# A change to a kernel

A Trainium2 kernel in Tile for eight cores. Each change is traced through the code before it is run; then its result is given, and at the end why.

## The inputs

From the reference program:

~~~python
D_MODEL = 1024
BATCH = 1
SEQ = 512
DEPTH = 2
GRID_W = 64
CTX_LEN = 256
HG_WIDTH = D_MODEL // 2
HG_HEADS = HG_WIDTH // 128
HG_DK = HG_WIDTH // HG_HEADS
HG_DV = HG_DK
ML_WIDTH = D_MODEL - HG_WIDTH
ML_HEADS = 4
ML_DK = ML_WIDTH // ML_HEADS // 2
ML_DV = ML_WIDTH // ML_HEADS
ML_CONV = 3
MIX_WIDTH = HG_WIDTH + ML_WIDTH
PROJ_DIM = 5 * HG_WIDTH + 2 * ML_HEADS * ML_DK + 2 * ML_WIDTH + 4 * ML_HEADS
CHUNK = 64
D_FF = 2816
N_EXPERTS = 8
TOP_K = 2
D_EXPERT = D_FF // TOP_K
DEEPNORM_ALPHA = (2 * DEPTH) ** 0.25
DEEPNORM_BETA = (8 * DEPTH) ** -0.25
LN_EPS = 1e-5
RMS_EPS = 1e-6
kernel_name = "hgrn2_mlstm_hybrid_dit_moe"
_drawn_inputs = setup_float32
def setup_float32(seed: int = 0) -> dict:
    key = jax.random.key(0)
    ks = jax.random.split(key, 24)
    nrm = jax.random.normal
    f32 = jnp.float32
    n_dense = (DEPTH + 1) // 2
    n_moe = DEPTH // 2
    d_in = D_MODEL ** -0.5
    ig_b = 0.1 * nrm(ks[10], (DEPTH, 2, 1, ML_HEADS), f32)
    fg_b = jnp.linspace(3.0, 6.0, ML_HEADS, dtype=f32) + 0.1 * nrm(ks[11], (DEPTH, 2, 1, ML_HEADS), f32)
    return {
        "x": nrm(ks[0], (BATCH, SEQ, D_MODEL), f32),
        "c": nrm(ks[1], (BATCH, D_MODEL), f32),
        "ctx": nrm(ks[2], (BATCH, CTX_LEN, D_MODEL), f32),
        "c_ctx": nrm(ks[3], (D_MODEL,), f32),
        "w_ada": 0.5 * d_in * nrm(ks[4], (DEPTH, D_MODEL, 6 * D_MODEL), f32),
        "b_ada": 0.02 * nrm(ks[5], (DEPTH, 6 * D_MODEL), f32),
        "w_in": d_in * nrm(ks[6], (DEPTH, D_MODEL, PROJ_DIM), f32),
        "ml_conv_w": (ML_CONV ** -0.5) * nrm(ks[7], (DEPTH, ML_CONV, 2 * ML_HEADS * ML_DK), f32),
        "ml_conv_b": 0.02 * nrm(ks[8], (DEPTH, 2 * ML_HEADS * ML_DK), f32),
        "hg_lower_bound": 0.1 * nrm(ks[9], (DEPTH, 2, HG_WIDTH), f32),
        "ml_gate_bias": jnp.concatenate([ig_b, fg_b], axis=2),
        "hg_norm": 1.0 + 0.05 * nrm(ks[12], (DEPTH, HG_HEADS, HG_DV), f32),
        "ml_norm": 1.0 + 0.05 * nrm(ks[13], (DEPTH, ML_HEADS, ML_DV), f32),
        "w_out": DEEPNORM_BETA * (MIX_WIDTH ** -0.5) * nrm(ks[14], (DEPTH, MIX_WIDTH, D_MODEL), f32),
        "ln_g": 1.0 + 0.05 * nrm(ks[15], (DEPTH, 2, D_MODEL), f32),
        "ln_b": 0.02 * nrm(ks[16], (DEPTH, 2, D_MODEL), f32),
        "ffn_w_gate_up": d_in * nrm(ks[17], (n_dense, D_MODEL, 2 * D_FF), f32),
        "ffn_w_down": DEEPNORM_BETA * (D_FF ** -0.5) * nrm(ks[18], (n_dense, D_FF, D_MODEL), f32),
        "router_w": d_in * nrm(ks[19], (n_moe, D_MODEL, N_EXPERTS), f32),
        "router_b": 0.01 * nrm(ks[20], (n_moe, N_EXPERTS), f32),
        "moe_w_gate_up": d_in * nrm(ks[21], (n_moe, N_EXPERTS, D_MODEL, 2 * D_EXPERT), f32),
        "moe_w_down": DEEPNORM_BETA * (D_EXPERT ** -0.5) * nrm(ks[22], (n_moe, N_EXPERTS, D_EXPERT, D_MODEL), f32),
    }
def setup_float32(seed=0):
    import zlib
    import numpy as np
    out = dict(_drawn_inputs(seed))
    spreads = {}
    factors = {'ctx': 6.237,
     'c_ctx': 4.363,
     'b_ada': 4.366,
     'ml_conv_b': 8.0,
     'hg_lower_bound': 23.779,
     'hg_norm': 8.0,
     'ml_norm': 8.0,
     'router_b': 47.431}
    for name, (base, spread) in spreads.items():
        noise = np.random.default_rng([zlib.crc32(name.encode()), seed]).standard_normal(out[name].shape)
        drawn = base * np.exp(spread * noise) if base else spread * noise
        out[name] = __import__('jax').numpy.asarray(drawn.astype(out[name].dtype))
    for name, factor in factors.items():
        out[name] = (out[name] * factor).astype(out[name].dtype)
    return out
def setup_inputs():
    return {k: jnp.asarray(v).astype(jnp.bfloat16) for k, v in setup_float32(0).items()}
~~~

## The kernel

This version passes the check below. Parts that the changes do not touch are left out, as marked.

~~~python
import contextlib
import ml_dtypes
import numpy as np
import concourse.bass as bass
import concourse.tile as tile
from concourse import mybir
F32 = mybir.dt.float32
BF = mybir.dt.bfloat16
U8 = mybir.dt.uint8
ALU = mybir.AluOpType
AF = mybir.ActivationFunctionType
RG = [list(range(8))]
ALPHA = 4.0 ** 0.25
LN_EPS = 1e-5
RMS_EPS = 1e-6
T = 768
LN32 = float(np.log(32.0))
MASKED = (1, 2, 4, 8)
SCAN = (
    """
ms K K2 f F pp:1 O z q c:0 qu:1 qk:1 ku:2 proj:2:0 w:0 l0:0 l0:1 qu:2 mg:0 ku:3
proj:2:1:0 qk:2 w:1 cv:0
lm:1 proj:2:1:1 qu:3 w:2 mg:1 D ku:4
lm:2 p:0 qk:3 qu:4 mg:2 cm:0 v:0 cv:1 ku:5 O2:1
lm:3 p:5 c:1 qk:4 qu:5 v:1 p:1 mg:3 cs:0 vc:0 cm:1 ku:6 O2:0
# ... lines 26 to 33 stand in the diff
proj:2:1:0 qk:2 w:1 cv:0
lm:1 proj:2:1:1 qu:3 w:2 mg:1  ku:4
lm:2 p:0 qk:3 qu:4 mg:2 cm:0 v:0 cv:1 ku:5
lm:3 p:5 c:1 qk:4 qu:5 v:1 p:1 mg:3 cs:0 vc:0 cm:1 ku:6
# ... lines 38 to 45 stand in the diff
    mybir.EngineType.PE,
    mybir.EngineType.Activation,
    mybir.EngineType.DVE,
    mybir.EngineType.Pool,
    mybir.EngineType.SP,
}
DIRECT = (16, 32, 64)
def input_shard_spec():
    return {
        "w_ada": (None, None, ("core_a", "core_b", "hbm")),
        "b_ada": (None, ("core_a", "core_b", "hbm")),
        "hg_lower_bound": (None, "hbm", ("core_a", "core_b")),
        "ml_gate_bias": (None, "hbm", None, ("core_a", "core_b")),
        "moe_w_gate_up": (None, ("core_a", "core_b", "hbm"), None, None),
        "moe_w_down": (None, ("core_a", "core_b", "hbm"), None, None),
    }
def _consts(nc):
    eye = np.eye(128, dtype=np.float32)
    own = np.zeros((128, 128), np.float32)
    part = 0
    for nts in ((0, 1), (2, 3, 4, 5)):
        for ab in range(2):
            for nt in nts:
                for q in range(8):
                    own[part, 16 * nt + 8 * ab + (7 - q if ab else q)] = 1.0
# ... lines 71 to 79 left out
    fixed = np.stack([eye, own], 1).astype(ml_dtypes.bfloat16)
# ... lines 81 to 108 left out
def kernel(tc, ins, outs):
# ... lines 110 to 119 left out
    with es:
        P1 = es.enter_context(tc.tile_pool(name="consts", bufs=1))
        W = es.enter_context(tc.tile_pool(name="weights", bufs=1))
        FW = es.enter_context(tc.tile_pool(name="ffnw", bufs=7))
        A = es.enter_context(tc.tile_pool(name="acts", bufs=1))
        PS = es.enter_context(tc.tile_pool(name="psum", bufs=1, space=bass.MemoryType.PSUM))
        def ps(name):
            return PS.tile([128, 512], F32, name=name, tag="ps", bufs=4)
        def lv(name):
            return PS.tile([128, 512], F32, name=name, tag="lv", bufs=4)
        V, S, G, TE, SP = nc.vector, nc.scalar, nc.gpsimd, nc.tensor, nc.sync
# ... lines 131 to 137 left out
        def busy(n, w, p=None):
            p = lv("busy") if p is None else p
            for _ in range(n):
                mm(p[:, 0:w], onesb[:], onesb[:, 0:1].to_broadcast([128, w]), True, True)
        def vcopy(o, i):
            V.tensor_copy(o, i)
        def scopy(o, i):
            S.activation(o, i, AF.Copy)
# ... lines 146 to 161 left out
        S.dma_start(out=pm4[:], in_=c_perm[bass.ds(d, 1), :, :, :].rearrange("o p x f -> (o p) x f"))
        perms, idb, ownp = (pm4[:, 0, :], pm4[:, 1, :]), fx[:, 0, :], fx[:, 1, :]
        vrB = P1.tile([90, 128], BF, name="vrB")
        G.dma_start(out=vrB[0:32, :], in_=ins["ln_g"][:, :, :].rearrange("l i (k p) -> (l i k) p", p=128))
        G.dma_start(out=vrB[32:64, :], in_=ins["ln_b"][:, :, :].rearrange("l i (k p) -> (l i k) p", p=128))
        G.dma_start(out=vrB[64:72, :], in_=ins["hg_norm"][:, :, :].rearrange("l h p -> (l h) p"))
        G.dma_start(out=vrB[72:80, :], in_=ins["ml_norm"][:, :, :].rearrange("l h p -> (l h) p"))
        G.dma_start(out=vrB[80:82, :], in_=ins["hg_lower_bound"][:, 0, :])
        cw = ins["ml_conv_w"][:, :, :].rearrange("l t (s c) -> (l t) s c", s=2)
        cb = ins["ml_conv_b"][:, :].rearrange("l (s c) -> l s c", s=2)
        G.dma_start(out=vrB[82:88, :].rearrange("r (s c) -> r s c", s=2), in_=cw[:, :, bass.ds(64 * h, 64)])
        G.dma_start(out=vrB[88:90, :].rearrange("r (s c) -> r s c", s=2), in_=cb[:, :, bass.ds(64 * h, 64)])
        ds2 = P1.tile([128, 2], F32, name="ds2")
        G.dma_start(out=ds2[:], in_=c_dsel[bass.ds(d, 1), :, :].rearrange("o p f -> (o p) f"))
# ... lines 176 to 179 left out
        def load_a(l, after=None):
# ... lines 181 to 184 left out
            SP.dma_start(out=wA[:, :, 0, :], in_=w[:, :, bass.ds(512 + 512 * d + 128 * h, 128)])
            return wA, wV
        def load_b(l, wA, wV, after=None):
# ... lines 188 to 190 left out
            SP.dma_start(out=wA[:, :, 1, :], in_=w[:, :, bass.ds(128 * h, 128)])
            for g in range(2):
                SP.dma_start(
                    out=wV[:, :, 256 + g : 257 + g],
                    in_=w[:, :, bass.ds(3584 + 8 * d + h + 4 * g, 1)],
                    allow_slow_non_contiguous=True,
                )
            SP.dma_start(out=wA[:, :, 2, 0:64], in_=w[:, :, bass.ds(2560 + 64 * h, 64)])
            SP.dma_start(out=wA[:, :, 2, 64:128], in_=w[:, :, bass.ds(2816 + 64 * h, 64)])
            SP.dma_start(out=wV[:, :, 0:128], in_=w[:, :, bass.ds(1536 + 128 * h, 128)])
            SP.dma_start(out=wV[:, :, 128:256], in_=w[:, :, bass.ds(3072 + 128 * h, 128)])
        def load_g(l, after=None):
# ... lines 203 to 209 left out
        def load_o(l):
            wO = [chunk("woc")[:, 0:4096].rearrange("p (k n) -> p k n", k=4) for _ in range(2)]
# ... lines 212 to 217 left out
        def load_ffn(c, after=None):
# ... lines 219 to 232 left out
        def warm(func, src):
            dm = A.tile([1, 1], F32, name="dm", tag="dm", bufs=4)
            S.activation(dm[:], src, func, bias=epsc[0:1, 0:1], scale=0.0)
        warm(AF.Tanh, epsc[0:1, 0:1])
        vcA = P1.tile([128, 28], F32, name="vcA")
        pva = ps("pva")
        mm(pva[:, 0:28], vrA[:], idb[0:28, 0:28], True, True)
        V.tensor_copy(vcA[:], pva[:, 0:28])
        sg = P1.tile([128, 16], F32, name="sg")
        S.activation(sg[:], pva[:, 0:16], AF.Tanh, scale=0.5)
        V.tensor_scalar(sg[:], sg[:], 0.5, 0.5, ALU.mult, ALU.add)
        cond = P1.tile([128, 8, 2], BF, name="cond")
        V.tensor_tensor(
            cond[:].rearrange("p k c -> p c k"),
            vcA[:, 0:16].rearrange("p (c k) -> p c k", c=2),
            sg[:].rearrange("p (c k) -> p c k", c=2),
            ALU.mult,
        )
        modc = [P1.tile([128, 2, 48], F32, name=f"modc{l}") for l in range(2)]
        malls = [P1.tile([128, 8, 12], F32, name=f"mall{l}") for l in range(2)]
        def mods_send(l):
            pm = ps("pm")
            wv = wada[l][:].rearrange("p (k n) -> p k n", k=8)
# ... lines 256 to 261 stand in the diff
                pm[:, 0:12].rearrange("p (g c) -> p g c", c=2),
                vcA[:, 16 + 6 * l : 22 + 6 * l].unsqueeze(2).to_broadcast([128, 6, 2]),
                ALU.add,
            )
            return mown
        def mods_recv(l):
            V.tensor_copy(
                modc[l][:].rearrange("p c (r t) -> p c r t", r=8),
                malls[l][:].rearrange("p r (t c) -> p c r t", c=2),
# ... lines 271 to 277 stand in the diff
            lwa = load_a(0, mrow0[0:1, 0:1])
            cc.wait_inc(recv, inc, acquire=[malls[0][:]])
        cf = P1.tile([128, 385], F32, name="cf")
        G.dma_start(out=cf[:], in_=c_f32[:, :])
        idf, upper, negm = cf[:, 0:128], cf[:, 128:256], cf[:, 256:384]
        mk = P1.tile([128, 6, 128], U8, name="mk")
        G.dma_start(out=mk[:], in_=c_mask[:, :, :])
        load_b(0, *lwa, malls[0][0:1, 0, 0:1])
        xo = A.tile([96, 1024], BF, name="xo", tag="xo")
        row = 0
        for name, nt in (("ctx", 2), ("x", 4)):
            for off in (8 * pid, (7 - pid) * 8 + 64):
                G.dma_start(
                    out=xo[row : row + 8 * nt, :],
                    in_=ins[name][0].rearrange("(t r) f -> t r f", t=nt)[:, bass.ds(off, 8), :],
                )
                row += 8 * nt
        wG = load_g(0)
        selt = P1.tile([128, 8], F32, name="selt")
        rb = P1.tile([128, 8], BF, name="rb")
        rw = P1.tile([128, 8, 8], BF, name="rw")
        wada.append(chunk("wada1"))
# ... lines 300 to 302 left out
        SP.dma_start(out=selt[:], in_=c_sel[bass.ds(pid, 1), :, :].rearrange("o e f -> (o e) f"))
# ... lines 304 to 311 left out
        hT = A.tile([128, 8, T], BF, name="hT", tag="hT")
        mods_recv(0)
        gbf = P1.tile([128, 2, 2], F32, name="gbf")
        vc = P1.tile([128, 90], F32, name="vc")
# ... lines 316 to 324 left out
        def column_consts():
            pvc = lv("pvc")
            mm(pvc[:, 0:90], vrB[:], idb[0:90, 0:90], True, True)
            V.tensor_copy(vc[:], pvc[:, 0:90])
            V.tensor_copy(gbf[:], gb[:])
            V.tensor_sub(oml1[:], vc[:, 80:81], vc[:, 81:82])
        def tap_consts():
            tv = vc[:, 82:88].rearrange("p (l t) -> p l t", l=2)
            V.tensor_scalar_mul(tapc[:], tv, ds2[:, 0:1])
            V.scalar_tensor_tensor(tapt[:], tv[:, :, ::-1], ds2[:, 1:2], tapc[:], ALU.mult, ALU.add)
            G.tensor_sub(su6[:], upper[0:6, 0:6], idf[0:6, 0:6])
        su6 = P1.tile([6, 6], F32, name="su6")
        def late_consts():
# ... lines 338 to 340 left out
            G.tensor_scalar(oml1[:], oml1[:], 0.5, 0.5, ALU.mult, ALU.add)
            for x, (m_, a_) in enumerate(((-0.25, 0.0), (0.25, 0.0), (0.5, 0.0), (-0.5, 1.0))):
                G.tensor_scalar(kfc[:, 1, x : x + 1], oml1[:], m_, a_, ALU.mult, ALU.add)
            G.tensor_scalar_mul(hnorm[:], vc[:, 64:80], 0.5)
        xrt = A.tile([128, 8, 96], F32, name="xres", tag="xres", bufs=2)
# ... lines 346 to 353 left out
        def own_mod(c):
# ... lines 355 to 358 left out
            G.tensor_tensor(ho0[:, :, a:b], tv, mbc(0, c, 0, 0, 8, b - a), ALU.add)
        def lncol(l, i):
            o = (l * 2 + i) * 8
            return vc[:, o : o + 8], vc[:, 32 + o : 40 + o]
        gpr = {}
        def fold(l, i, l2, m_shift, m_scale):
# ... lines 365 to 372 left out
            G.tensor_tensor(t[:, :, 1, :], t[:, :, 1, :], modc[l2][:, :, 8 * m_shift : 8 * m_shift + 8], ALU.add)
            gpr[l, i] = t
        def layer_norm(xr, pv, l, m, i, nctx, ntok):
# ... lines 376 to 379 left out
            for half in range(2):
# ... lines 381 to 387 left out
                V.scalar_tensor_tensor(uv, xr[:, k0:k1, 0:ntok], ALPHA, uv, ALU.mult, ALU.add)
# ... lines 389 to 427 left out
        def modulated(nt, l, i, nctx, ntok, dt, tag):
# ... lines 429 to 432 left out
            if nctx:
                tmc = A.tile([128, 8, 32], F32, name="tmc", tag="ktok")
                G.tensor_tensor(tmc[:], nt[:, :, 0:nctx], cols(1, 0, 0, 8, nctx), ALU.mult)
                G.tensor_tensor(hm[:, :, 0:nctx], tmc[:], cols(1, 1, 0, 8, nctx), ALU.add)
            nx = ntok - nctx
            tmp = A.tile([128, 5, 64], F32, name="hmt", tag="sq", bufs=2)
            V.tensor_tensor(tmp[:], nt[:, 0:5, nctx:ntok], cols(0, 0, 0, 5, nx), ALU.mult)
            V.tensor_tensor(hm[:, 0:5, nctx:ntok], tmp[:], cols(0, 1, 0, 5, nx), ALU.add)
# ... lines 441 to 449 left out
        def affine(nt, l, i, ntok):
            x2 = A.tile([128, 8, 96], F32, name="x2", tag="xres", bufs=2)
# ... lines 452 to 454 left out
            G.tensor_tensor(xv, xv, b.unsqueeze(2).to_broadcast([128, 8, ntok]), ALU.add)
            return x2
        xg = None
        for l in range(2):
# ... lines 459 to 465 left out
            GM = ((0, 3), (3, 6)) if l == 0 else ((2, 4), (4, 6))
            if l == 1:
                hT = A.tile([128, 8, T], BF, name="hT", tag="hT")
# ... lines 469 to 472 left out
            def turn(k, part):
                a, b = ((0, 2), (2, 6))[part]
                p = ph[k, part] = (ps if part else lv)("ph")
                for lt in range(a, b):
                    nat = pick(lt, 1 - lt if lt < 2 else 7 - lt)
                    src, f0 = (xg[k // 4], 128 * (k % 4)) if l else (xt, 128 * k)
                    lh = src[:, bass.ds(nat, 1), f0 : f0 + 128].rearrange("p o f -> p (o f)")
                    mm(p[:, 128 * (lt - a) : 128 * (lt - a) + 128], lh, perms[l], True, True)
            def settle(k, part):
                a, b = ((0, 256), (256, T))[part]
                o, i = hT[:, k, a:b], ph[k, part][:, 0 : b - a]
                on_v = (k + part) % 2
                if l:
                    (vcopy if on_v else scopy)(o, i)
                elif on_v:
                    V.tensor_scalar(o, i, mcol(0, 1 - part, 1, k), mcol(0, 1 - part, 0, k), ALU.mult, ALU.add)
                else:
                    S.activation(o, i, AF.Identity, bias=mcol(0, 1 - part, 0, k), scale=mcol(0, 1 - part, 1, k))
            def first_proj(k):
                for i in range(2):
                    mm(sh["p", 0, i][:, 0:384], wA[:, k, 0, :], hT[:, k, 384 * i : 384 * i + 384], k == 0, k == 7)
# ... lines 494 to 503 left out
            for k in range(8):
                settle(k, 0)
                settle(k, 1)
                if k < 5:
                    turn(k + 3, 0)
                    turn(k + 3, 1)
                if k:
                    first_proj(k - 1)
            first_proj(7)
            scr = A.tile([128, 3072], F32, name="scr", tag="xt")
            Qf, Kf, f1, sgq = (scr[:, 768 * x : 768 * x + 768] for x in range(4))
            QB = [A.tile([128, T], BF, name=f"QB{x}", tag=f"QB{x}") for x in range(2)]
            KB = [A.tile([128, T], BF, name=f"KB{x}", tag=f"KB{x}") for x in range(3)]
            at = A.tile([128, 6, 128], BF, name="at", tag="at")
            vt = A.tile([128, 6, 257], BF, name="vt", tag="vt")
            gz = A.tile([128, 6, 2], F32, name="gz", tag="gz")
            mneg = A.tile([128, T], F32, name="mneg", tag="t3c")
            mdt = A.tile([128, T], F32, name="mdt", tag="mdt")
            g6 = A.tile([128, 8, 6], F32, name="g6", tag="g6")
            ab, lf, cs, Bc, ac, nac, fl, ngi = (g6[:, x, :] for x in range(8))
            zb = A.tile([128, T], BF, name="zb", tag="t3a")
            zs = A.tile([128, T], F32, name="zs", tag="t3b")
# ... lines 526 to 532 stand in the diff
            stb = A.tile([128, 5, 128], BF, name="stb", tag="stb")
            sts = [A.tile([128, 128], F32, name=f"st{x}", tag=f"st{x}") for x in range(2)]
            sv = snd[:].rearrange("p s (y t a q) -> p s y t a q", y=2, t=nto, a=2)
            c0 = 128 * lt0
            def clear():
                G.memset(KB[1][:], 0.0)
                G.memset(KB[2][:], 0.0)
                G.memset(at[:], 0.0)
                G.memset(vt[:, :, 256:257], 1.0)
            def ship(p, y, ga, gb_, engs):
                pv4 = p[:, 0 : 128 * (gb_ - ga)].rearrange("p (t s q) -> p s t q", s=16, q=8)
                o = sv[:, :, y, ga - lt0 : gb_ - lt0]
                engs[0](o[:, :, :, 0, :], pv4[:, 0:8])
                engs[1](o[:, :, :, 1, :], pv4[:, ::-1, :, ::-1][:, 0:8])
            def proj(j, i, part=None):
                a, b = 128 * GA[i][0], 128 * GA[i][1]
                if not part:
                    sh["p", j, i] = ps("pj")
                p = sh["p", j, i]
                for k in range(8) if part is None else range(4 * part, 4 * part + 4):
                    mm(p[:, 0 : b - a], wA[:, k, j, :], hT[:, k, a:b], k == 0, k == 7)
            def proj_both(j):
                for i in range(2):
                    sh["p", j, i] = ps("pj")
                for k in range(8):
                    for i in range(2):
                        a, b = seg(i)
                        mm(sh["p", j, i][:, 0 : b - a], wA[:, k, j, :], hT[:, k, a:b], k == 0, k == 7)
            def seg(i):
                return 128 * GA[i][0], 128 * GA[i][1]
            def feat_f():
# ... lines 564 to 566 left out
                for i in range(2):
                    a, b = seg(i)
                    V.tensor_scalar(Kf[:, a:b], sgq[:, a:b], kfc[:, l, 0:1], kfc[:, l, 1:2], ALU.mult, ALU.add)
                    S.activation(KB[0][:, a:b], Kf[:, a:b], AF.Copy)
                    V.tensor_scalar(f1[:, a:b], sgq[:, a:b], kfc[:, l, 2:3], kfc[:, l, 3:4], ALU.mult, ALU.add)
            def feat_q():
                sqs = []
                for i in range(2):
                    sq = A.tile([128, 384], F32, name="sq", tag="sq", bufs=2)
                    S.activation(sq[:], sh["p", 1, i][:, 0:384], AF.Tanh, scale=0.5)
                    sqs.append(sq)
                for i in range(2):
                    a, b = seg(i)
                    V.scalar_tensor_tensor(Qf[:, a:b], sqs[i][:], 1.0, sh["p", 1, i][:, 0:384], ALU.add, ALU.mult)
                    S.activation(QB[0][:, a:b], Qf[:, a:b], AF.Copy)
            def fprod():
                fts = [f1]
                for x in range(7):
                    nb = T >> (x + 1)
                    fv = fts[-1][:, 0 : 2 * nb].rearrange("p (b two) -> p b two", two=2)
                    fn = A.tile([128, nb], F32, name=f"ft{x}", tag=f"ft{x}")
                    (V if x == 0 else G).tensor_tensor(fn[:], fv[:, :, 0], fv[:, :, 1], ALU.mult)
                    fts.append(fn)
                sh["ft"] = fts
            def halves(t, hh, half, start):
                return t[:, start:T].rearrange("p (b two e) -> p b two e", two=2, e=hh)[:, :, half, :]
            def qupd(x):
                if x == 1:
                    V.tensor_tensor(Qf[:, c0:T], Qf[:, c0:T], f1[:, c0:T], ALU.mult)
                    return
                hh = 1 << (x - 2)
                nb = T // (2 * hh)
                fv = sh["ft"][x - 2][:, 0 : 2 * nb].rearrange("p (b two) -> p b two", two=2)
# ... lines 600 to 602 left out
            def qcst(x):
                qb = QB[x % 2]
                if x == 1:
                    S.activation(qb[:, c0:T], Qf[:, c0:T], AF.Copy)
# ... lines 607 to 611 left out
            def kstep(x):
                hh = 1 << (x - 2)
                nb = T // (2 * hh)
                fv = sh["ft"][x - 2][:, 0 : 2 * nb].rearrange("p (b two) -> p b two", two=2)
                kv = halves(Kf, hh, 0, 0)
                G.tensor_tensor(kv, kv, fv[:, :, 1].unsqueeze(2).to_broadcast([128, nb, hh]), ALU.mult)
# ... lines 618 to 623 left out
            def qcast():
                G.tensor_copy(QB[0][:, c0:T], Qf[:, c0:T])
            def idle():
                busy(6, 512)
            def first_mm(g):
                if g == 0:
                    sh["pl", 0] = [lv("pl") for _ in GO]
# ... lines 631 to 633 left out
                (ga, gb_), pl = GO[n], sh["pl", 0][n]
                for lt in range(ga, gb_):
                    o, t0 = 128 * (lt - ga), 128 * lt
                    mm(pl[:, o : o + 128], KB[0][:, t0 : t0 + 128], QB[0][:, t0 : t0 + 128], True, True)
            def levelmm(x):
# ... lines 639 to 641 left out
                if not direct or hh == DIRECT[0]:
                    sh["pl", x] = [lv("pl") for _ in GO]
                tiles = sh["pl", 5 if direct else x]
                for (ga, gb_), pl in zip(GO, tiles):
                    for lt in range(ga, gb_):
                        o, t0 = 128 * (lt - ga), 128 * lt
# ... lines 648 to 658 left out
            def merge(x):
                for (ga, gb_), pl in zip(GO, sh["pl", x]):
                    n = gb_ - ga
                    V.copy_predicated(
                        at[:, ga:gb_, :],
# ... lines 664 to 666 left out
            def gates_mm():
                pgz = ps("pgz")
                for lt in range(6):
                    for k in range(8):
                        mm(pgz[:, 2 * lt : 2 * lt + 2], hT[:, k, 128 * lt : 128 * lt + 128], wV[:, k, 256:258], k == 0, k == 7)
                sh["pgz"] = pgz
            def chain(x):
                gi, gf = gz[:, :, 0], gz[:, :, 1]
                if x == 0:
                    V.tensor_tensor(
# ... lines 677 to 679 left out
                        ALU.add,
# ... lines 681 to 698 left out
                elif x == 4:
                    V.tensor_copy(Bc, sh["pb"][:, 0:6])
                    V.scalar_tensor_tensor(ac, gz[:, :, 0], -LN32, Bc, ALU.add, ALU.subtract)
                else:
                    V.tensor_sub(fl, sh["pmm"][:, 0:6], Bc)
                    S.activation(fl, fl, AF.Exp)
                    for (ga, gb_), p in zip(GM, sh["pmb"]):
                        n = gb_ - ga
                        S.activation(mneg[:, 128 * ga : 128 * gb_], p[:, 0 : 128 * n], AF.Copy)
            def logsig(x):
                y, u, e, t = nac, ac, fl, Bc
                if x == 0:
                    V.tensor_scalar(y, ab, -0.30685, 1.0, ALU.mult, ALU.add)
# ... lines 712 to 714 left out
                else:
                    V.tensor_tensor(t, e, u, ALU.mult)
                    V.scalar_tensor_tensor(y, t, -1.0, y, ALU.add, ALU.add)
# ... lines 718 to 722 left out
                V.tensor_tensor_scan(cs[:, 1:6], onesf[:, 0:5], lf[:, 0:5], 0.0, ALU.mult, ALU.add)
            def chain_mm(x):
# ... lines 725 to 737 left out
                else:
# ... lines 739 to 742 left out
                    for ga, gb_ in GM:
                        p = ps("pmb")
                        for lt in range(ga, gb_):
                            for y in range(2):
                                mm(
                                    p[:, 128 * (lt - ga) : 128 * (lt - ga) + 128],
                                    idb[0:6, lt : lt + 1].to_broadcast([6, 128]),
# ... lines 750 to 754 left out
            def maskrow(x):
                ga, gb_ = GM[x]
                n = gb_ - ga
                G.tensor_tensor(
                    mdt[:, 128 * ga : 128 * gb_].rearrange("p (n w) -> p n w", n=n),
                    mneg[:, 128 * ga : 128 * gb_].rearrange("p (n w) -> p n w", n=n),
                    negm.unsqueeze(1).to_broadcast([128, n, 128]),
                    ALU.add,
# ... lines 763 to 766 left out
            def conv_mm(i):
# ... lines 768 to 772 left out
                for s, n, wdt in ((0, 1, 256), (256, 2, 64)) if a == 0 else ((384, 6, 64),):
                    zv = z[:, s - a : s - a + n * wdt].rearrange("p (n w) -> p n w", n=n)
                    iv = zb[:, s : s + n * wdt].rearrange("p (n w) -> p n w", n=n)
                    mm(zv[:, :, 1:wdt], dg[:, 0, :], iv[:, :, 0 : wdt - 1], False, False, skip_group_check=True)
                    mm(zv[:, :, 0 : wdt - 1], dg[:, 2, :], iv[:, :, 1:wdt], False, True, skip_group_check=True)
            def conv_silu(i):
                a, b = seg(i)
                S.activation(zs[:, a:b], sh["z", i][:, 0 : b - a], AF.Tanh, scale=0.5)
                V.scalar_tensor_tensor(mqk[:, a:b], zs[:, a:b], 1.0, sh["z", i][:, 0 : b - a], ALU.add, ALU.mult)
            def kshift(i):
                a, b = seg(i)
                p = ps("pmk")
                mm(p[0:64, 0:384], idb[:, 64:128], mqk[:, a:b], True, True)
                sh["mk", i] = p
            def kshift_copy(i):
                a, b = seg(i)
                S.activation(mkT[:, a:b], sh["mk", i][0:64, 0:384], AF.Copy)
            def vals(lt):
                pv = sh["pv", lt] = ps("pv")
                for k in range(8):
                    mm(pv[:, 0:256], hT[:, k, 128 * lt : 128 * lt + 128], wV[:, k, 0:256], k == 0, k == 7)
            def vals_copy(lt):
                S.activation(vt[:, lt, 0:256], sh["pv", lt][:, 0:256], AF.Copy)
            def kt(x):
                ga, gb_ = ((0, 3), (3, 5))[x]
                if x == 0:
                    sh["ktok"] = A.tile([128, 640], BF, name="ktok", tag="ktok")
# ... lines 800 to 822 stand in the diff
                for lt in range(ga, gb_):
                    o = 128 * (lt - ga)
                    mm(po[:, o : o + 128], vt[:, lt, 0:128], at[:, lt, :], lt == ga, lt == 0, skip_group_check=True)
            def hg_state(x):
                ga, gb_ = GM[x]
                po = sh["poh", x]
                for lt in range(max(ga, 1), gb_):
                    o = 128 * (lt - ga)
                    mm(po[:, o : o + 128], stb[:, lt - 1, :], QB[0][:, 128 * lt : 128 * lt + 128], False, True, skip_group_check=True)
            def hg_ship(x):
                ship(sh["poh", x], 0, *GM[x], (scopy, scopy))
            mat = []
            def att_e(j):
                i0 = max(j, lt0) * 128
                wdt = T - i0
                if j < 2:
                    et = sh["et", j] = A.tile([128, T], F32, name="et", tag="et", bufs=2)
                elif j == 3:
                    et = sh["et", j] = A.tile([128, 512], F32, name="et3", tag="t3a")
                else:
                    et = sh["et", j] = (sgq, None, zs[:, 0:384], zs[:, 384:768])[j - 2]
                bias = ac[:, j : j + 1]
                if j >= lt0:
                    S.activation(et[:, 0:128], mdt[:, 128 * j : 128 * j + 128], AF.Exp, bias=bias)
                    if wdt > 128:
                        S.activation(et[:, 128:wdt], mneg[:, i0 + 128 : T], AF.Exp, bias=bias)
                else:
                    S.activation(et[:, 0:wdt], mneg[:, i0:T], AF.Exp, bias=bias)
# ... lines 851 to 858 stand in the diff
                    mm(psj[:, 0 : b - a], mkT[:, 128 * j : 128 * j + 128], mqk[0:64, i0 + a : i0 + b], True, True)
                    V.tensor_tensor(mt[:, a:b], psj[:, 0 : b - a], sh["et", j][:, a:b], ALU.mult)
                mat.append((mt, i0))
            def att_o(x):
                ga, gb_ = GM[x]
                n = gb_ - ga
                po = sh["po", x] = ps("po")
                pov = po[:, 0 : 129 * n].rearrange("p (i v) -> p i v", i=n)
                for i in range(ga, gb_):
                    for j in range(i + 1):
                        mt, i0 = mat[j]
                        o = 128 * i - i0
                        mm(pov[:, i - ga, :], mt[:, o : o + 128], vt[:, j, 128:257], j == 0, j == i)
            def att_n(x):
                ga, gb_ = GM[x]
                n = gb_ - ga
                pov = sh["po", x][:, 0 : 129 * n].rearrange("p (i v) -> p i v", i=n)
                dn = A.tile([128, 2, 3], F32, name="dn", tag="dn", bufs=2)
                V.scalar_tensor_tensor(dn[:, 0, 0:n], pov[:, :, 128], -1.0, fl[:, ga:gb_], ALU.mult, ALU.max)
                V.tensor_tensor(dn[:, 0, 0:n], dn[:, 0, 0:n], pov[:, :, 128], ALU.max)
                V.reciprocal(dn[:, 1, 0:n], dn[:, 0, 0:n])
                V.tensor_tensor(
                    otok[:, ga:gb_, :], pov[:, :, 0:128], dn[:, 1, 0:n].unsqueeze(2).to_broadcast([128, n, 128]), ALU.mult
                )
                pt = sh["pt", x] = ps("pt")
                for i in range(ga, gb_):
                    mm(pt[:, 128 * (i - ga) : 128 * (i - ga) + 128], otok[:, i, :], idb, True, True)
            def att_ship(x):
                ship(sh["pt", x], 1, *GM[x], (scopy, vcopy if x else scopy))
            def og(y, part):
                if part == 0:
                    sh["pg", y] = ps("pg")
                pgv = sh["pg", y][:, 0:384].rearrange("p (m t) -> p m t", m=4)[:, :, 0:ntok]
                for m in (2 * part, 2 * part + 1):
                    for k in range(8):
                        mm(pgv[:, m, :], wG[:, k, y, 128 * m : 128 * m + 128], ho[:, k, 0:ntok], k == 0, k == 7)
            def og_act(y):
                pgv = sh["pg", y][:, 0:384].rearrange("p (m t) -> p m t", m=4)[:, :, 0:ntok]
                gv = gt[:, 4 * y : 4 * y + 4, 0:ntok]
                nb_ = hnorm[:, 8 * y + 4 * l : 8 * y + 4 * l + 4].unsqueeze(2).to_broadcast([128, 4, ntok])
                S.activation(gv, pgv, AF.Tanh, scale=0.5)
                if y == 0:
                    V.scalar_tensor_tensor(gv, gv, 1.0, pgv, ALU.add, ALU.mult)
                    G.tensor_tensor(gv, gv, nb_, ALU.mult)
                else:
# ... lines 904 to 910 stand in the diff
            def own2(c):
                if l == 0:
                    own_mod(c)
            def consts():
                if l == 0:
                    column_consts()
            def taps():
                if l == 0:
                    tap_consts()
            def diags():
                for x in range(3):
                    G.tensor_scalar_mul(dg[:, x, :], idb, tapt[:, l, x : x + 1])
            def consts2():
                if l == 0:
                    late_consts()
                    fold(0, 0, 0, 3, 4)
# ... lines 927 to 933 stand in the diff
                    name, *args = step.split(":")
                    ops[name](*(int(x) for x in args))
            run(SCAN[l])
            rcv = A.tile([128, 8, 2 * ntok], BF, name="rcv", tag="et", bufs=2)
# ... lines 938 to 944 stand in the diff
                ffn += [load_ffn(c, g1) for c in range(3, 6)]
                ffn += [load_ffn(c) for c in range(6, 11)]
            else:
                load_moe(3, g1)
                load_moe(4)
                load_moe(5)
            warm(AF.Sqrt, gt[0:1, 7, 0:1])
            y32 = A.tile([128, 8, 96], F32, name="y32", tag="t3c")
            rv = rcv[:].rearrange("p (h d) (y t a q) -> p h d y t a q", d=2, y=2, t=nto, a=2)
            yv = y32[:, :, 0:ntok].rearrange("p (y h) (t a q) -> p y h t a q", y=2, a=2, q=8)
            for y in range(2):
                for a in range(2):
                    eng = V
                    for s, e in ((0, 2), (2, 6)) if l == 0 else ((0, 4),):
                        eng.tensor_tensor(
                            yv[:, y, :, s:e, a, :], rv[:, :, 0, y, s:e, a, :], rv[:, :, 1, y, s:e, 1 - a, :][:, :, ::-1, :], ALU.add
                        )
            ysq = A.tile([128, 8, 96], BF, name="ysq", tag="otok")
            prc = ps("prc")
            for y in range(2):
                m0, m1 = 4 * y, 4 * y + 4
                S.activation(ysq[:, m0:m1, 0:ntok], y32[:, m0:m1, 0:ntok], AF.Square)
# ... lines 967 to 985 left out
                    for x in range(2):
                        mm(
                            prv[:, m, :],
                            rsh[0:ntok, x, m0 + m : m0 + m + 1].to_broadcast([ntok, 128]),
                            idb[0:ntok, 0:ntok],
                            x == 0,
                            x == 1,
                        )
                V.tensor_tensor(yb[:, m0:m1, 0:ntok], yg[:, m0:m1, 0:ntok], prv, ALU.mult)
            pxs = [ps("px") for _ in range(2)]
            pxv = [p[:, 0:384].rearrange("p (m t) -> p m t", m=4) for p in pxs]
            for mh in range(2):
                for kh in range(2):
                    for m in range(4 * mh, 4 * mh + 4):
                        for k in range(4 * kh, 4 * kh + 4):
                            mm(
                                pxv[m // 4][:, m % 4, 0:ntok],
                                wO[kh][:, k - 4 * kh, 128 * m : 128 * m + 128],
                                yb[:, k, 0:ntok],
                                k == 0 and m % 4 == 0,
                                k == 7,
# ... lines 1007 to 1013 stand in the diff
                pfv = [p[:, 0:384].rearrange("p (m t) -> p m t", m=4) for p in pfo]
                acts = {}
                def up(c):
                    gu, _ = ffn[c]
                    pgu = lv("pgu")
                    pguv = pgu[:, 0:384].rearrange("p (g m t) -> p g m t", g=2, m=2)
                    for g in range(2):
                        for m in range(2):
                            for k in range(8):
                                mm(pguv[:, g, m, :], gu[:, k, g, 128 * m : 128 * m + 128], h2[:, k, :], k == 0, k == 7)
                    sl = A.tile([128, 2, 96], F32, name="sl", tag="sl", bufs=2)
                    S.activation(sl[:], pguv[:, 0], AF.Tanh, scale=0.5)
                    ac2 = A.tile([128, 2, 96], BF, name="ac2", tag="ac2", bufs=2)
                    V.scalar_tensor_tensor(sl[:], sl[:], 1.0, pguv[:, 0], ALU.add, ALU.mult)
                    V.scalar_tensor_tensor(ac2[:], sl[:], 0.5, pguv[:, 1], ALU.mult, ALU.mult)
                    acts[c] = ac2
                def down(c):
                    _, wd = ffn[c]
                    for m in range(8):
                        for k in range(2):
                            mm(
# ... lines 1035 to 1045 left out
                for c in range(1, 11):
                    up(c)
                    down(c - 1)
                    if c == 1:
                        mown1 = sh["mrow1"]
# ... lines 1051 to 1067 left out
                with tc.collective(replica_groups=RG, shared_outs=[x_[:] for x_ in xg], sems=2) as cc:
# ... lines 1069 to 1071 left out
                    for half in range(2):
# ... lines 1073 to 1076 left out
                        (vcopy if half else scopy)(xsend[:, fs], ptk[0:96, :])
# ... lines 1078 to 1095 left out
                def load_moe(c, after=None):
                    wdt = 256 if c < 5 else 128
# ... lines 1098 to 1102 left out
                    SP.dma_start(out=gu[:, :, 0, 0:wdt], in_=msrc[:, :, 256 * c : 256 * c + wdt])
                    SP.dma_start(out=gu[:, :, 1, 0:wdt], in_=msrc[:, :, 1408 + 256 * c : 1408 + 256 * c + wdt])
                    SP.dma_start(out=wd[:, 0 : wdt // 128, :], in_=mdsrc[:, 2 * c : 2 * c + wdt // 128, :])
# ... lines 1106 to 1109 left out
            else:
# ... lines 1111 to 1118 left out
                for half in range(2):
# ... lines 1120 to 1122 left out
                    if half == 0:
                        scopy(hsend[:, 0:512], ptk[0:64, :])
                busy(10, 512)
                lg = A.tile([64, 8], F32, name="lg", tag="lg")
                V.tensor_tensor(lg[:], plg[0:64, 0:8], rb[0:64, :], ALU.add)
# ... lines 1128 to 1132 left out
                vcopy(hsend[:, 512:1024], ptk[0:64, :])
# ... lines 1134 to 1137 left out
                V.tensor_scalar(cb_[:], cb_[:], 0.5, 0.5, ALU.mult, ALU.add)
                V.scalar_tensor_tensor(cb_[:], lg[:], t8[:, 1:2], cb_[:], ALU.is_ge, ALU.mult)
                big = A.tile([128, 6144], BF, name="hgs", tag="hT")
                hg_ = big[:, 0:4096].rearrange("p (t f) -> p t f", t=4)
                hs = big[:, 4096:6144].rearrange("p (k n) -> p k n", k=8)
# ... lines 1143 to 1157 left out
                V.tensor_reduce(wtk, cg[:], mybir.AxisListType.X, ALU.add)
# ... lines 1159 to 1176 left out
                def moe_block(s0, ns):
                    nst = ns // 128
                    oh = A.tile([128, 4, ns], BF, name="oh", tag="et", bufs=2)
# ... lines 1180 to 1184 left out
                    for kk in range(4):
# ... lines 1186 to 1190 left out
                        (scopy if kk % 2 else vcopy)(
                            hs[:, 2 * kk : 2 * kk + 2, 0:ns], pg[:, 0 : 2 * ns].rearrange("p (k n) -> p k n", k=2)
                        )
                    pds_ = {}
                    def eup(m):
                        gu, _ = moe[m // 2]
                        c0 = 128 * (m % 2)
                        pg = lv("pgm")
                        for g in range(2):
                            for k in range(8):
                                mm(pg[:, ns * g : ns * g + ns], gu[:, k, g, c0 : c0 + 128], hs[:, k, 0:ns], k == 0, k == 7)
                        sl = A.tile([128, 256], F32, name="slm", tag="sq", bufs=2)
                        S.activation(sl[:, 0:ns], pg[:, 0:ns], AF.Tanh, scale=0.5)
                        V.scalar_tensor_tensor(sl[:, 0:ns], sl[:, 0:ns], 1.0, pg[:, 0:ns], ALU.add, ALU.mult)
                        V.scalar_tensor_tensor(actm[:, m, 0:ns], sl[:, 0:ns], 0.5, pg[:, ns : 2 * ns], ALU.mult, ALU.mult)
                    def edown(m):
                        _, wd = moe[m // 2]
                        for st in range(nst):
                            for f in range(2):
                                if m == 0:
                                    pds_[st, f] = ps("pdn")
                                mm(
                                    pds_[st, f][:],
                                    actm[:, m, 128 * st : 128 * st + 128],
# ... lines 1215 to 1219 left out
                    oht = A.tile([128, 2, 512], BF, name="oht", tag="et", bufs=2)
                    pw = ps("pw")
                    for st in range(nst):
                        for t in range(4):
                            for x in range(2):
                                mm(
                                    pw[:, st : st + 1],
                                    oh[:, t, 128 * st : 128 * st + 128],
# ... lines 1228 to 1233 left out
                    for st in range(nst):
                        pt = ps("pot")
                        for t in range(4):
                            mm(pt[:, 128 * t : 128 * t + 128], oh[:, t, 128 * st : 128 * st + 128], idb, True, True)
                        scopy(oht[:, st, :], pt[:])
# ... lines 1239 to 1242 left out
                    for st in range(nst):
                        S.activation(ysl[:, st, 0:512], pds_[st, 0][:], AF.Copy, scale=wsl[:, st : st + 1])
                        V.tensor_scalar_mul(ysl[:, st, 512:1024], pds_[st, 1][:], wsl[:, st : st + 1])
                    for f in range(8):
                        pd = lv("pso")
                        for st in range(nst):
                            mm(pd[:], ysl[:, st, 128 * f : 128 * f + 128], oht[:, st, :], st == 0, st == nst - 1)
                        pdv = pd[:].rearrange("p (t r q) -> p r t q", t=4, r=8)
                        mv = moh[f // 4][:, :, f % 4, :].rearrange("p r (t q) -> p r t q", t=4)
                        if s0 == 0:
                            (scopy if f % 2 else vcopy)(mv, pdv)
                        else:
                            V.tensor_tensor(mv, mv, pdv, ALU.add)
# ... lines 1256 to 1292 left out
                with tc.collective(replica_groups=RG, shared_outs=[xf[:]], sems=2) as cc:
                    incs = []
                    for half in range(2):
# ... lines 1296 to 1299 left out
                        for a in range(2):
                            nva = ntv[:, k0:k1, a, :, ::-1] if a else ntv[:, k0:k1, a]
                            V.tensor_tensor(
# ... lines 1303 to 1305 left out
                                ALU.add,
# ... lines 1307 to 1310 left out
                        (vcopy if half else scopy)(xsend[:, fs], ptk[0:64, :])
# ... lines 1312 to 1330 left out
~~~

## The check

Each version is built for the chip and then run in the instruction-level simulator with its race detector on. The run must end, and the outputs must be finite and agree with the reference within bounds. A version can fail by a data race, a semaphore race, a deadlock, NaN or inf, wrong values, a read of memory that it has not written, or a refusal by the build. The simulator fills memory that was never written with NaN and refuses most reads of bytes that still belong to an earlier tile. Tile gives a tile its slot at its first write; tiles of one tag take their slots in the order in which the code first writes them, while other ready work may be reordered; a deadlock over slots is found when the kernel is built. The race detector takes semaphore waits and drains, with what follows from them, as order. Queue order serves between TensorE's matmuls and transposes, except in the row-tile case below; on another engine it does not order a compute instruction's write after an earlier compute instruction's read, whatever the distance. It also counts as data races, when nothing orders them, two engines on one PSUM bank and 32-partition quadrant, reads included; two matmuls from different row tiles of one tiling mode into one bank and quadrant; and two Pool instructions in which different Q7 cores both read or both write the same 16 partitions, the cores being counted from each operand's start partition. A wait on an engine's compute instruction covers its earlier compute instructions. Most reads of SBUF or PSUM bytes last written under another tensor's name are refused, padding included.

## Change 1, to the kernel above

~~~diff
--- before.py
+++ after.py
@@ -26,8 +26,8 @@
 lm:4 c:2 qk:5 qu:6 c:4 v:2 p:2 vc:1 mg:4 ku:7
 lm:5 c:3 qk:6 qu:7 v:3 vc:2 cs:1 k:0 mr:0 ku:8
 lm:6 qk:7 qu:8 k:1 kc:0 v:4 vc:3 mr:1 kc:1 e:0
-lm:7 s:0 v:5 vc:4 e:1 mg:5 kt:0 kt:1 s:1
-vc:5 kv:0 kv:1 qc e:2 s:2 st:0 st:1 e:3 hi:0 hi:1 st:2 s:3 g:0:0 e:4 st:3 s:4 o:0 e:5 st:4 s:5 g:0:1 hs:0 hs:1 g:1:0 o:1 n:0 hx:0 hx:1 g:1:1 n:1 x:0 x:1
+lm:7 kt:0 kt:1 s:0 v:5 vc:4 kv:0 kv:1 e:1 mg:5 s:1
+e:2 vc:5 st:0 st:1 qc hi:0 s:2 e:3 hi:1 st:2 s:3 e:4 g:0:0 st:3 s:4 o:0 e:5 st:4 s:5 n:0 o:1 g:0:1 hs:0 hs:1 hx:0 hx:1 n:1 x:0 g:1:0 g:1:1 x:1
 """,
     """
 ms D f F pp:1 z q c:0 qu:1 qk:1 ku:2 proj:2:0 w:0 l0:0 l0:1 qu:2 mg:0 ku:3
@@ -38,8 +38,8 @@
 lm:4 c:2 qk:5 qu:6 c:4 v:2 p:2 vc:1 mg:4 ku:7
 lm:5 c:3 qk:6 qu:7 v:3 vc:2 cs:1 k:0 mr:0 ku:8
 lm:6 qk:7 qu:8 k:1 kc:0 v:4 vc:3 mr:1 kc:1 e:0
-lm:7 s:0 v:5 vc:4 e:1 mg:5 kt:0 kt:1 s:1
-vc:5 kv:0 kv:1 qc  e:2 s:2 st:0 st:1 e:3 hi:0 hi:1 st:2 s:3 g:0:0 e:4 st:3 s:4 o:0 e:5 st:4 s:5 g:0:1 hs:0 hs:1 g:1:0 o:1 n:0 hx:0 hx:1 g:1:1 n:1 x:0 x:1
+lm:7 kt:0 kt:1 s:0 v:5 vc:4 kv:0 kv:1 e:1 mg:5 s:1
+e:2 vc:5 st:0 st:1 qc hi:0 s:2 e:3 hi:1 st:2 s:3 e:4 g:0:0 st:3 s:4 o:0 e:5 st:4 s:5 n:0 o:1 g:0:1 hs:0 hs:1 hx:0 hx:1 n:1 x:0 g:1:0 g:1:1 x:1
 """,
 )
 ORDERED = {
@@ -256,6 +256,8 @@
             for t in range(6):
                 for k in range(8):
                     mm(pm[:, 2 * t : 2 * t + 2], wv[:, k, 128 * t : 128 * t + 128], cond[:, k, :], k == 0, k == 7)
+            return pm
+        def mods_out(l, pm):
             mown = P1.tile([128, 12], F32, name=f"mown{l}")
             V.tensor_tensor(
                 mown[:].rearrange("p (g c) -> p g c", c=2),
@@ -271,7 +273,7 @@
             )
             for m in (1, 4):
                 V.tensor_scalar_add(modc[l][:, :, 8 * m : 8 * m + 8], modc[l][:, :, 8 * m : 8 * m + 8], 1.0)
-        mrow0 = mods_send(0)
+        mrow0 = mods_out(0, mods_send(0))
         with tc.collective(replica_groups=RG, shared_outs=[malls[0][:]], sems=1) as cc:
             (recv,) = cc.sems
             inc = cc.remote_dma_broadcast_einops(malls[0][:], mrow0[:], remote_sem=recv, repeat="R p f -> S p R f")
@@ -526,7 +528,8 @@
             dg = A.tile([128, 3, 128], BF, name="dg", tag="ktok")
             mqk = A.tile([128, T], BF, name="mqk", tag="mqk")
             mkT = A.tile([64, T], BF, name="mkT", tag="mkT")
-            matall = A.tile([128, 2688], BF, name="matall", tag="hT")
+            late = A.tile([128, 1280], F32, name="matall", tag="hT")
+            matall, dsb = late[:, 640:1280].bitcast(BF), late[:, 0:640]
             gt = A.tile([128, 8, 96], F32, name="gt", tag="gt")
             snd = A.tile([128, 8, 2 * ntok], BF, name="snd", tag="snd")
             otok = A.tile([128, 6, 128], BF, name="otok", tag="otok")
@@ -800,23 +803,21 @@
                 ktok, p = sh["ktok"], lv("pkt")
                 for lt in range(ga, gb_):
                     mm(p[:, 128 * (lt - ga) : 128 * (lt - ga) + 128], kbuf(8)[:, 128 * lt : 128 * lt + 128], idb, True, True)
-                (vcopy if x else scopy)(ktok[:, 128 * ga : 128 * gb_], p[:, 0 : 128 * (gb_ - ga)])
+                scopy(ktok[:, 128 * ga : 128 * gb_], p[:, 0 : 128 * (gb_ - ga)])
             def kv(x):
                 ga, gb_ = ((0, 3), (3, 5))[x]
                 p = ps("pds")
                 for lt in range(ga, gb_):
                     o = 128 * (lt - ga)
                     mm(p[:, o : o + 128], sh["ktok"][:, 128 * lt : 128 * lt + 128], vt[:, lt, 0:128], True, True)
-                    sh["ds", lt] = p[:, o : o + 128]
+                scopy(dsb[:, 128 * ga : 128 * gb_], p[:, 0 : 128 * (gb_ - ga)])
             def stt(lt):
-                st = sts[lt % 2]
-                if lt == 0:
-                    V.tensor_copy(st[:], sh["ds", 0])
-                else:
-                    V.scalar_tensor_tensor(
-                        st[:], sts[1 - lt % 2][:], sh["ft"][7][:, lt : lt + 1], sh["ds", lt], ALU.mult, ALU.add
-                    )
-                G.tensor_copy(stb[:, lt, :], st[:])
+                cur = dsb[:, 128 * lt : 128 * lt + 128]
+                if lt:
+                    t = sts[lt % 2][:]
+                    G.tensor_scalar_mul(t, dsb[:, 128 * lt - 128 : 128 * lt], sh["ft"][7][:, lt : lt + 1])
+                    G.tensor_tensor(cur, t, cur, ALU.add)
+                G.tensor_copy(stb[:, lt, :], cur)
             def hg_in(x):
                 ga, gb_ = GM[x]
                 po = sh["poh", x] = lv("poh")
@@ -851,8 +852,11 @@
             def att_s(j):
                 i0 = max(j, lt0) * 128
                 wdt = T - i0
-                off = sum(m.shape[-1] for m, _ in mat)
-                mt = matall[:, off : off + wdt]
+                if j < 2:
+                    mt = A.tile([128, T], BF, name="matj", tag="sq", bufs=2)[:, 0:wdt]
+                else:
+                    off = sum(m.shape[-1] for m, _ in mat[2:])
+                    mt = matall[:, off : off + wdt]
                 for a in range(0, wdt, 512):
                     b = min(wdt, a + 512)
                     psj = ps("psj")
@@ -904,7 +908,10 @@
                     V.scalar_tensor_tensor(gv, gv, 1.0, nb_, ALU.add, ALU.mult)
             def mods1():
                 if l == 0:
-                    sh["mrow1"] = mods_send(1)
+                    sh["pm1"] = mods_send(1)
+            def mods1_out():
+                if l == 0:
+                    sh["mrow1"] = mods_out(1, sh["pm1"])
             def own():
                 if l == 0:
                     own_tokens()
@@ -927,7 +934,7 @@
             ops = dict(
                 proj=proj, f=feat_f, q=feat_q, F=fprod, qu=qupd, qk=qcst, ku=kstep, lm=levelmm, mg=merge, z=gates_mm, ms=clear, c=chain, p=chain_mm, K=consts, K2=taps, D=diags, K3=consts2, l0=first_mm, qc=qcast, Z=idle, O2=own2, w=logsig, pp=proj_both, mr=maskrow, cv=conv, cm=conv_mm, cs=conv_silu,
                 k=kshift, kc=kshift_copy, v=vals, vc=vals_copy, kt=kt, kv=kv, st=stt, hi=hg_in, hs=hg_state, hx=hg_ship,
-                e=att_e, s=att_s, o=att_o, n=att_n, x=att_ship, g=og, ga=og_act, M=mods1, O=own,
+                e=att_e, s=att_s, o=att_o, n=att_n, x=att_ship, g=og, ga=og_act, M=mods1, M2=mods1_out, O=own,
             )
             def run(steps):
                 for step in steps.split():
@@ -938,7 +945,7 @@
             with tc.collective(replica_groups=RG, shared_outs=[rcv[:]], sems=1) as cc:
                 (recv,) = cc.sems
                 inc = cc.remote_dma_broadcast_einops(rcv[:], snd[:], remote_sem=recv, rearrange="R p S f -> S p R f")
-                run("K3 ga:0 ga:1")
+                run("M K3 ga:0 ga:1")
                 cc.wait_inc(recv, inc, acquire=[rcv[:]])
             g1 = rcv[0:1, 0, 0:1]
             if l == 0:
@@ -1007,7 +1014,7 @@
                                 skip_group_check=True,
                             )
             nt = layer_norm(xres, pxv, l, 2, 0, nctx, ntok)
-            run("M")
+            run("M2")
             if l == 0:
                 h2 = modulated(nt, 0, 0, nctx, ntok, BF, "ho")
                 pfo = [ps("pfo") for _ in range(2)]
~~~

### Trace

1. Hunks in order.
 - SCAN, both layers: `kt` ahead of `s:0`, `kv` after `vc:4`, `vc:5` after `e:2`; `st`, `hi`, `n`, `o`, `x`, `g` reordered.
 - `mods_send` split: it returns PSUM tile `pm` (tag `ps`); `mods_out` adds the bias into `mown`.
 - `mrow0` calls both halves.
 - `late` [128,1280] F32, tag `hT`, split into `dsb` (640 F32) and `matall` (bitcast BF).
 - `kt`: both copies on ScalarE. `kv`: PSUM goes to `dsb`. `stt`: moved to GpSimd, reading SBUF.
 - `att_s`: j<2 takes `matj`, tag `sq`, bufs 2.
 - `mods1`/`mods1_out`, table entry `M2`; `M` runs inside the collective, `M2` after the layer norm.

2. Sizes of `late`. It takes 1280·4 = 5120 bytes; `hT` takes 8·768·2 = 12288, so the tag does not grow. `late[:, 640:1280].bitcast(BF)` gives 640·2 = 1280 BF columns. `att_s` widths for j=2..5, with i0 = max(j,lt0)·128 and lt0 either 0 or 2, are 512, 384, 256, 128, summing to 1280. Offsets from `mat[2:]` are 0, 512, 896, 1152, and the last piece ends at 1280. The fit is exact in both layers. `dsb` holds five tiles of 128: `kv:0` writes 0:384 and `kv:1` writes 384:640.

3. Is the slot of tag `hT` free when `late` is first written? The first write is now `scopy(dsb[:, 128 * ga : 128 * gb_], ...)` in `kv:0`. Printed readers of `hT` are the projections, `gates_mm` and `vals`, of which `v:5` is last, and it stands before `kv:0`. `vc:5` reads only PSUM `pv`; `og` reads `ho`. No printed reader of `hT` follows. The older order put a `matall` write in `s:0` before `v:5`; the new one is easier.

4. `matj`: 768·2 = 1536 bytes, equal to `sq` at 384·4. `feat_q` takes both slots at step `q`, and its last reads are the two `scalar_tensor_tensor` calls there. `s:0` and `s:1` then take the slots and hold them until `o:1`. The next printed user, `hmt`, comes in `modulated` after `att_o`. Layer 1 `feat_q` follows later still. Layer 1 j<2: width 768−256 = 512 and i0 = 256; `att_o` with i=5 reads offset 640−256 = 384, ending at 512. In bounds.

5. Who writes `dsb` before `stt` reads it? `kv:0` and `kv:1` precede `st:0`. They need `ktok` from `kt:0 kt:1` (earlier) and `vt[:, lt, 0:128]` for lt 0..4; `vc:4` precedes `kv:0`. The late `vc:5` matters only to `hi:1` and `o:1`, which follow it; in `hi:0`, lt stays within 0..2, or 2..3 in layer 1.

6. Recurrence by hand. lt=0: `stb[0]` = dsb0. lt=1: `t` = dsb0·ft7[1]; `cur` = t + dsb1; copied to `stb[1]`. lt=4: `t` = the updated dsb3·ft7[4], added to dsb4. This is the former recurrence, since `cur` is updated in place. `sh["ft"][7]` is `ft6` with 768>>7 = 6 columns, enough for index 4. All operands are SBUF; the Trainium skill states GpSimd cannot touch PSUM, and moving `ds` into SBUF satisfies that. Question: can successive Pool instructions see stale bytes across Q7 cores? Every operand starts at partition 0, so each core rereads its own 16 partitions, and the Tile-tracked dependency supplies a wait. `hs:0 hs:1` stand after `st:4`, so `stb[0..4]` are written first.

7. `ps` slots (four) in the new scan. After `v:4`: psj, psj (s:0, widths 512 and 256), pv5, pds0, pds1, psj, psj (s:1), psj (s:2). pds1 waits for a psj of `s:0`, freed by VectorE with `e:0` earlier. The second psj of `s:1` can take a slot freed by the `kv` copies, and pv5 is freed by `vc:5`, which sits behind `e:2` on ScalarE; `e:2` needs `mneg`, `ac` and `sgq`, none dependent on `s:1`. No cycle. Later, pg0 stays held from `g:0:0`; psj4, po0, psj5 fill the rest. pt0 takes one freed by a psj or po; po1 and pt1 follow. At pt1 the holders are at most pg0, pt0, po1, leaving one. pg1 then has po1's slot after `n:1`, and `x:0` frees pt0.

8. `lv` slots: in layer 0 pl5 holds two until `mg:5`; `kt:0`, `kt:1` take the other two, which `mg:4` on an earlier line released. `mg:5` precedes `hi:0`, and the `kt` copies release pkt. `ktok` shares its tag with `dg`, whose last use is the convolution steps, earlier than `kt`.

9. `pm` life. `M` runs with pg0, pg1 and perhaps pt1 live: pm is the fourth. `ga:0 ga:1` free two. It is then held across prc, the prv tiles, px0, px1 and the layer norm until `M2`. With pm held three remain: prc is finished before prv feeds `yb`; the prv tiles are freed by the `yb` multiply, so px0 and px1 get slots. During `layer_norm` pm, px0 and px1 may all be live, leaving one `ps` slot. Could the layer norm need two at once? Its PSUM tiles are in lines left out, so no cycle can be shown. Slots come from a free pool: pg0 already outlives more than four later `ps` tiles.

10. `M` contents. The 48 matmuls read `wada[1]` and `cond`, both written well before layer 0's exchange. Each two-column group starts and stops before the next, so a start flag clearing the bank's bits harms no open sum. Nothing else writes pm before `M2`. `mods_out(1, sh["pm1"])` adds the bias columns `vcA[:, 22:28]` and sets `sh["mrow1"]` before `mown1 = sh["mrow1"]` at c == 1. In layer 1 both do nothing. `M` adds no remote write or semaphore to the collective.

11. Remaining: `kt:1` on ScalarE only changes engine. `qc` after `st:1` still precedes `hs:0`. `hx` follows `hs`, and `x:0`, `x:1` follow `n:0`, `n:1`. `og` parts keep 0 before 1 for each y.

12. Weighing: no printed line shows a race, a stale read or a changed value. The riskiest new access is the long-held `pm` across the layer norm; on the printed lines pm, px0 and px1 make three of four slots, and `run("M2")` ends the hold before `pfo` is taken. The next risk is `dsb` over `hT`, closed by `v:5` preceding `kv:0`. The forecast is a pass, with a slot deadlock in the unseen layer-norm lines as the leading alternative.

Verdict before the run: it passes the check (chance of passing: 77 in 100).

### Result

The version passed the check.

## Why change 1 passed

A near version was refused by the build:

~~~text
ValueError: Not enough space for pool "acts" with 91.90625 kb per partition, max_allocated=0 in MemoryType.SB. There was 89.65625 kb per partition left
Pool allocated at kernel.py:136
~~~

From that version to this one:

~~~diff
--- before.py
+++ after.py
@@ -529,5 +529,6 @@
             mqk = A.tile([128, T], BF, name="mqk", tag="mqk")
             mkT = A.tile([64, T], BF, name="mkT", tag="mkT")
-            matall = A.tile([128, 1280], BF, name="matall", tag="hT")
+            late = A.tile([128, 1280], F32, name="matall", tag="hT")
+            matall, dsb = late[:, 640:1280].bitcast(BF), late[:, 0:640]
             gt = A.tile([128, 8, 96], F32, name="gt", tag="gt")
             snd = A.tile([128, 8, 2 * ntok], BF, name="snd", tag="snd")
@@ -810,9 +811,6 @@
                     o = 128 * (lt - ga)
                     mm(p[:, o : o + 128], sh["ktok"][:, 128 * lt : 128 * lt + 128], vt[:, lt, 0:128], True, True)
-                if x == 0:
-                    sh["ds"] = A.tile([128, 640], F32, name="dsb", tag="t3c2")
-                scopy(sh["ds"][:, 128 * ga : 128 * gb_], p[:, 0 : 128 * (gb_ - ga)])
+                scopy(dsb[:, 128 * ga : 128 * gb_], p[:, 0 : 128 * (gb_ - ga)])
             def stt(lt):
-                dsb = sh["ds"]
                 cur = dsb[:, 128 * lt : 128 * lt + 128]
                 if lt:
~~~

The place easiest to break was the 2560 bytes per partition of `dsb`. GpSimd cannot read PSUM (a Trainium skill rule), so moving `stt` there needs `scopy(dsb[:, 128 * ga : 128 * gb_], ...)` into SBUF.

The near version gave that copy its own tag, `tag="t3c2"`: 640·4 = 2560 bytes, 2.5 KB. Its message asks for 91.90625 KB with 89.65625 KB left, 2.25 KB too much. Without that tag the pool needs 89.40625 KB, so 0.25 KB stays free. The rule comes from the message: pool "acts" must fit what is left.

`late = A.tile([128, 1280], F32, name="matall", tag="hT")` puts `dsb` under a tag already sized by `hT` at 8·768·2 = 12288 bytes; `late` takes 5120, so nothing grows. `late[:, 640:1280].bitcast(BF)` gives 1280 columns, exactly 512 + 384 + 256 + 128 for j = 2 to 5.

Sharing the slot adds no wait that could close a cycle: the last printed `hT` read, `v:5`, stands before the first `late` write, in `kv:0`, in both SCAN strings. That order is not required: the kernel before the change wrote `matall`, under the same tag, in `s:0` ahead of `v:5`, and it passed. Values hold because `cur` is updated in place, so the next step reads the accumulated state.

On a chip. No chip run of this version is shown, and a pass in the simulator leaves that open.

The trace in hindsight. The forecast was right. Step 2 decided it: the tag does not grow. Step 3 is true, but the order of `v:5` and `kv:0` was not what the near version lacked. Recounted: 5120 against 12288 bytes, 1280 BF columns, 48 matmuls in `M`, 6 columns in `ft6`. One list is short: in step 7, `e:2` also reads `mdt` for its first 128 columns, since j = 2 is not below `lt0` in either layer; `mr:0` and `mr:1` write `mdt` on earlier lines, so it does not depend on `s:1` and the conclusion stands. The trace never formed the pool total; the near run shows only 0.25 KB was spare. Step 9 rested on left-out lines of `layer_norm`, and step 8 takes two `pl` tiles though `GO` is not printed. The build's success settles both doubts: no slot deadlock, with `pm` held until `run("M2")`. No second fault was named.

To carry over. When a change moves PSUM results into a new SBUF buffer in a nearly full pool, check whether its tag adds bytes or fits under a larger tag, and that no read still owed to the old tenant depends on the new tile's first write.
